# A change to a kernel

A Trainium2 kernel in raw Bass. Each change is traced through the code before it is run; then its result is given, and at the end why.

## The inputs

From the reference program:

~~~python
D_MODEL = 1024
BATCH = 1
SEQ = 1024
DEPTH = 1
GRID_W = 64
CTX_LEN = 256
N_BRANCH = 4
CONF_D = 512
CONF_K = 31
SSD_D = 768
SSD_HEADS = 12
SSD_HEAD_DIM = 64
SSD_GROUPS = 4
SSD_HPG = SSD_HEADS // SSD_GROUPS
SSD_STATE = 128
SSD_CONV_K = 3
SSD_CHUNK = 128
SSD_BC = SSD_GROUPS * SSD_STATE
SSD_XBC = SSD_D + 2 * SSD_BC
SSD_PROJ = SSD_D + SSD_XBC + 2 * SSD_HEADS
HY_D = 512
HY_ORDER = 2
HY_SHORT_K = 3
HY_EMB = 33
HY_BANDS = (HY_EMB - 1) // 2
HY_HID = 64
HY_N_FILT = HY_ORDER * 2 * HY_D
HY_MIN_DECAY = math.log(1e-2) / 1.5
HY_MAX_DECAY = math.log(1e-2) / 0.3
SC_D = 512
SC_K = 3
OFF_A = 0
OFF_B = OFF_A + 2 * CONF_D
OFF_C = OFF_B + SSD_PROJ
OFF_D = OFF_C + 3 * HY_D
OFF_G = OFF_D + 3 * SC_D
PROJ_TOTAL = OFF_G + N_BRANCH * D_MODEL
MOE_GROUPS = 4
MOE_EPG = 8
MOE_EXPERTS = MOE_GROUPS * MOE_EPG
MOE_TOP_K = 2
MOE_FF = 512
MOE_BLOCK = 128
DN_ALPHA = (2 * DEPTH) ** 0.25
DN_BETA = (8 * DEPTH) ** -0.25
LN_EPS = 1e-5
F32 = jnp.float32
~~~

The reference program's inputs, by name, type and shape:

~~~text
x: float32 [1, 1024, 1024]
c: float32 [1, 1024]
ctx: float32 [1, 256, 1024]
c_ctx: float32 [1024]
w_mod: float32 [1, 1024, 6144]
b_mod: float32 [1, 6144]
ln_g: float32 [1, 2, 1024]
ln_b: float32 [1, 2, 1024]
w_in: float32 [1, 1024, 10776]
conf_dw_w: float32 [1, 31, 512]
conf_dw_b: float32 [1, 512]
conf_ln_g: float32 [1, 512]
conf_ln_b: float32 [1, 512]
ssd_conv_w: float32 [1, 3, 1792]
ssd_conv_b: float32 [1, 1792]
ssd_a_log: float32 [1, 2, 12]
ssd_dt_bias: float32 [1, 2, 12]
ssd_d: float32 [1, 12]
ssd_norm_g: float32 [1, 768]
hy_short_w: float32 [1, 3, 1536]
hy_short_b: float32 [1, 1536]
hy_w1: float32 [1, 33, 64]
hy_b1: float32 [1, 64]
hy_w2: float32 [1, 64, 64]
hy_b2: float32 [1, 64]
hy_freq: float32 [1, 2, 64]
hy_w3: float32 [1, 64, 2048]
hy_bias: float32 [1, 2, 512]
sc_conv_w: float32 [1, 3, 512]
w_branch_a: float32 [1, 512, 1024]
w_branch_b: float32 [1, 768, 1024]
w_branch_c: float32 [1, 512, 1024]
w_branch_d: float32 [1, 512, 1024]
w_out: float32 [1, 1024, 1024]
rt_group_w: float32 [1, 1024, 4]
rt_group_b: float32 [1, 4]
rt_expert_w: float32 [1, 1024, 32]
rt_expert_b: float32 [1, 32]
ex_w_gate: float32 [1, 32, 1024, 512]
ex_w_up: float32 [1, 32, 1024, 512]
ex_w_down: float32 [1, 32, 512, 1024]
~~~

## The kernel

This version passes the check below. Parts that the changes do not touch are left out, as marked.

~~~python
import math
from dataclasses import dataclass
from contextlib import ExitStack, contextmanager
import numpy as np
import concourse.bass as bass
from concourse import mybir
F32 = mybir.dt.float32
F32R = mybir.dt.float32r
I32 = mybir.dt.int32
ALU = mybir.AluOpType
ACT = mybir.ActivationFunctionType
AX = mybir.AxisListType
P = 128
D = 1024
T = 1024
KT = D // P
# ... lines 17 to 29 left out
HY_D = 512
# ... lines 31 to 48 left out
HALF_C = HY_D // CH_HALVES
# ... lines 50 to 63 left out
    at, first = 0, {}
# ... lines 65 to 70 left out
EARLY = 2 * KT
# ... lines 72 to 77 left out
OFF_D = OFF_C + 3 * HY_D
# ... lines 79 to 83 left out
COLS = {
    "b_mod": EARLY, "hy_b1": 1, "hy_b2": 1, "hy_f1": 1, "hy_f2": 1,
# ... lines 86 to 93 left out
CONSTS = {
    "ident": P, "upto": P, "from": P, "before": P, "iota": P,
# ... lines 96 to 98 left out
    at, out = 0, {}
# ... lines 100 to 103 left out
COL_AT, N_COLS = places(COLS)
ROW_AT, N_ROWS = places(ROWS)
CONST_AT, N_CONSTS = places(CONSTS)
def shape_constants():
# ... lines 108 to 111 left out
    put("ident", np.eye(P))
# ... lines 113 to 127 left out
    deltas = np.abs(np.linspace(math.log(1e-2) / 1.5, math.log(1e-2) / 0.3, 4 * HY_D, dtype=np.float32))
# ... lines 129 to 154 left out
    kt, n = w.shape[0] // P, w.shape[1] // P
# ... lines 156 to 162 left out
        self.eng, self.sem, self.start, self.steps = eng, sem, 0, 0
# ... lines 164 to 171 left out
        before, steps = self.start, self.steps
# ... lines 173 to 181 left out
class Ring:
    def __init__(self, nc, ctx):
        self.nc = nc
        self.buf = ctx.enter_context(nc.sbuf_tensor("ring", [P, RING, KT * P], F32))
        self.rest = twin(nc, "ring", [P, RING, KT * P])
        self.landed = [ctx.enter_context(nc.semaphore(f"ring_landed{s}")) for s in range(RING)]
        self.freed = ctx.enter_context(nc.semaphore("ring_freed"))
# ... lines 189 to 192 left out
        at = 0
# ... lines 194 to 200 left out
    def load(self, sp, item, slot, src):
        sp.wait_ge(self.freed, item + 1)
        sp.dma_start(self.buf[:, slot, 0:src.shape[-1]], src).then_inc(self.landed[slot], 16)
# ... lines 204 to 216 left out
                for slot in range(RING):
                    self.load(sp, j * RING + (base + RING + slot), slot, source(j + 1, slot))
        turn = count // RING
        if count % RING:
            for slot in range(RING):
                if slot < count % RING:
                    self.load(sp, base + turn * RING + slot, slot, source(turn, slot))
                else:
                    sp.wait_ge(self.freed, base + turn * RING + slot + 1)
                    sp.sem_inc(self.landed[slot], 16)
        if n + 1 < len(self.segments):
            base, count, source, _ = self.segments[n + 1]
            for slot in range(RING):
                self.load(sp, base + slot, slot, source(0, slot))
    def arrived(self, pe, base, turn, slot):
        pe.wait_ge(self.landed[slot], turn * 16 + (base // RING + 1) * 16)
    def done(self, item):
        return item + RING + 1
class Kernel:
    def __init__(self, nc, a, ctx):
        self.nc, self.a = nc, a
        self.ring = Ring(nc, ctx)
        sb = self.resident(ctx)
        self.uT = sb("uT", [P, KT, T])
        self.uT_rest = twin(nc, "uT", [P, KT, T])
        self.spare = sb("spare", [P, KT, T])
        self.uT_upper = twin(nc, "uT_upper", [P, KT, T])
        self.cols = sb("cols", [P, N_COLS])
        self.consts = sb("consts", [P, N_CONSTS])
        self.ones = sb("ones", [P, P])
        self.mod = sb("mod", [P, EARLY, 2])
        self.ccs = sb("ccs", [P, KT, 2])
        self.norm = sb("norm", [P, 2, 2 * HY_D // P])
        self.ps = ctx.enter_context(nc.psum_tensor("ps", [P, 8, 512], F32))
    def resident(self, ctx):
        return lambda name, shape, dt=F32: ctx.enter_context(self.nc.sbuf_tensor(f"sb_{name}", shape, dt))
    def col(self, name, i=0, n=1):
        at = COL_AT[name][0] + i
        return self.cols[:, at:at + n]
    def const(self, name, i=0, n=None):
        at, end = CONST_AT[name]
        return self.consts[:, at + i:end if n is None else at + i + n]
    def row(self, name):
        at, end = ROW_AT[name]
        return self.a["rows"][0, at:end].partition_broadcast(P)
    @contextmanager
    def stage(self, name):
        nc, sems = self.nc, []
        with ExitStack() as ctx:
            def sb(n, shape, dt=F32):
                return ctx.enter_context(nc.sbuf_tensor(f"{name}_{n}", shape, dt))
            def sem(n):
                s = nc.alloc_semaphore(f"{name}_{n}")
                sems.append(s)
                return s
            yield sb, sem
            nc.clear_and_free_semaphores(sems)
            nc.all_engine_barrier()
    def split_product(self, slot, upper, x_rest, x_upper, out, cols, kt=KT, ready=None):
        lo, hi = cols
        for k in range(kt):
            weights = slice(k * P, (k + 1) * P)
            if ready is not None:
                ready(k)
            w = upper[:, slot % upper.shape[1], weights]
            parts = ((w, x_upper), (w, x_rest), (self.ring.rest[:, slot, weights], x_upper))
            for n, (weight, x) in enumerate(parts):
                last = self.nc.tensor.matmul(out, weight, x[:, k, lo:hi], start=(k == 0 and n == 0),
                                             stop=(k == kt - 1 and n == 2))
        return last
    def split(self, v, ch, x, upper, rest, ready):
        ch.step(self.nc.vector.tensor_copy(upper, x))
        ch.wait()
        self.nc.vector.tensor_tensor(rest, x, upper.bitcast(F32), ALU.subtract).then_inc(ready, 1)
    def product(self, slot, rhs, out, cols, kt=KT):
        for k in range(kt):
            last = self.nc.tensor.matmul(out, self.ring.buf[:, slot, k * P:(k + 1) * P],
                                         rhs[:, k, cols[0]:cols[1]], start=(k == 0), stop=(k == kt - 1))
        return last
# ... lines 296 to 305 stand in the diff
    with k.stage("front") as (sb, sem):
        sb("arena", [P, 25 * kilo // 4])
        def at(name, kb, shape, dt=F32):
            return placed(nc, f"front_{name}", shape, dt, base_at + int(kb * kilo))
        even, odd = at("even", 0, [P, TT, 2, HY_D]), at("odd", 32, [P, TT, 2, HY_D])
        mag_sum = at("mag_sum", 64, [P, 2, 2, HY_D])
# ... lines 312 to 318 stand in the diff
        spec = at("spec", 72, [P, 2, RADIX, HY_D])
        upper = at("upper", 104, [P, 2, KT * P], F32R)
        window = k.uT[:, :, :].rearrange("p (b k) t -> p b (k t)", b=4)
        filt = k.spare[:, 4:6, :].rearrange("p b (d c) -> p b d c", d=2)
        mags = k.spare[:, 6:8, :].rearrange("p b (d c) -> p b d c", d=2)
        flat = scratch[:, :, :].rearrange("p k t -> p (k t)")
        spot = 2 * (T + 2)
        line = flat[:, 0:spot].rearrange("p (b t) -> p b t", b=2)
        conv = flat[:, spot:spot + 2 * T].rearrange("p (b t) -> p b t", b=2)
        shaped = flat[:, spot + 2 * T:spot + 4 * T].rearrange("p (b t) -> p b t", b=2)
        cc_in, feat_in, w3_in, consts_in, deltas_in, silu_c = (sem(x) for x in (
            "cc_in", "feat_in", "w3_in", "consts_in", "deltas_in", "silu_c"))
        pre_ready, arg_ready, hid_ready = sem("pre_ready"), sem("arg_ready"), sem("hid_ready")
        filt_mm, filt_read, window_ready = sem("filt_mm"), sem("filt_read"), sem("window_ready")
# ... lines 333 to 338 stand in the diff
            "sums_mm", "second_ready", "sums_read", "spec_ready"))
        stored, last_stored = [sem("stored0"), sem("stored1")], sem("last_stored")
        cast, w_split, blank, lined, hy_dve, convolved, shaped_ready, turned_mm, turned_ready = (sem(x) for x in (
            "cast", "w_split", "blank", "lined", "hy_dve", "convolved", "shaped_ready", "turned_mm", "turned_ready"))
        mod_base = ring.claim(EARLY)
        dft_base = ring.claim(len(units))
        hy_base = ring.claim(n_hy)
        def split_at(n):
            return {2: (0, 1), 3: (2,), 4: (3, 4), 5: (5,), 6: (6, 7)}.get(n, ())
        def store(eng, n, done):
            kt, comp, o = units[n]
            eng.wait_ge(spec_ready, 2 * n + 2)
            for h in range(CH_HALVES):
                eng.dma_start(a["spectra"][(o * CH_HALVES + h) * KTILES + kt, :, comp, :, :],
                              spec[:, n % 2, :, h * HALF_C:(h + 1) * HALF_C]).then_inc(done, 16)
        def stored_all(eng):
            for b in range(2):
                eng.wait_ge(stored[b], 2 * 16 * len(range(b, len(units) - 1, 2)))
            eng.wait_ge(last_stored, 2 * 16)
        def sums_done(eng, n):
            if n % HY_ORDER:
                eng.wait_ge(ring.freed, ring.done(dft_base + n))
            else:
                eng.wait_ge(sums_mm, n // HY_ORDER + 1)
        def banks(m):
            return 2 * (m % 2)
        with nc.Block() as block:
            @block.sync
            def _(sp):
                sp.dma_start(cc[:, :, :], a["ccT"]).then_inc(cc_in, 16)
                for dst, src in ((featT[:, :], a["featT"]), (w1[:, :], a["hy_w1"]), (k.cols[:, :], a["cols"]),
                                 (w2[:, :], a["hy_w2"])):
                    sp.dma_start(dst, src).then_inc(feat_in, 16)
                sp.dma_start(w3[:, :], a["hy_w3"]).then_inc(w3_in, 16)
                sp.dma_start(k.consts[:, :], a["consts"]).then_inc(consts_in, 16)
                sp.dma_start(deltas[:, :], a["neg_deltas"][0].partition_broadcast(P)).then_inc(deltas_in, 16)
                sp.dma_start(bias[:, :, :].rearrange("p o c -> p (o c)"),
                             a["rows"][:, ROW_AT["hy_bias"][0]:ROW_AT["hy_bias"][1]]).then_inc(bias_in, 16)
                ring.stream(sp)
                sp.wait_ge(filt_read, len(halves))
                sp.dma_start(k.uT[:, :, :], a["xT"].rearrange("(k p) t -> p k t", p=P)).then_inc(x_in, 16)
                ring.stream(sp)
                store(sp, len(units) - 1, last_stored)
                ring.stream(sp)
                stored_all(sp)
            @block.tensor
            def _(pe):
                def modulation(m):
                    slot = m % RING
                    ring.arrived(pe, mod_base, m // RING, slot)
# ... lines 389 to 396 stand in the diff
                        pe.wait_ge(filt_read, n - 1)
                    for d in range(2):
                        for q in (n, n + 1):
                            t, o = halves[q]
                            h, spot = t // 4, t % 4 * P
                            part = slice(h * HY_HID, (h + 1) * HY_HID)
                            row = 2 * o + d
                            mm = nc.tensor.matmul(ps[:, 2 * (q % 3) + d, :], hid[part, 1, spot:spot + P],
                                                  w3[part, row * HY_D:(row + 1) * HY_D], start=True, stop=True)
                            if d:
                                mm.then_inc(filt_mm, 1)
                def block_sum(n, bank, slot, first, of):
                    kt, comp, o = units[n]
                    for i, t in enumerate(of):
                        mm = nc.tensor.matmul(ps[:, 4 * (n % 2) + bank, :],
                                              ring.buf[:, slot, (first + i) * P:(first + i + 1) * P],
                                              (even, odd)[comp][:, t, o, :], start=(i == 0), stop=(i == len(of) - 1))
                    return mm
                def norms():
                    pe.wait_ge(summed, len(halves) + 1)
                    pe.wait_ge(ones_set, 1)
                    for o in range(HY_ORDER):
                        for d in range(2):
                            nc.tensor.matmul(ps[0:1, 4 + o, :], k.ones[:, 0:1], mag_sum[:, o, d, :],
                                             start=(d == 0), stop=(d == 1))
                        for m in range(HM):
                            for d in range(2):
                                mm = nc.tensor.matmul(ps[:, 7, o * HM + m:o * HM + m + 1],
                                                      mag_sum[:, o, d, m * P:(m + 1) * P], k.ones[:, 0:1],
                                                      start=(d == 0), stop=(d == 1))
                    mm.then_inc(norm_mm, 1)
                def project(m):
                    pe.wait_ge(w_split, m + 1)
                    if m == 0:
                        pe.wait_ge(u_split, KT)
                        pe.wait_ge(sums_read, len(units) - 1)
                    if m >= 2:
                        pe.wait_ge(lined, m - 1)
                    for h, cols in enumerate(HALVES):
                        mm = k.split_product(m % RING, upper, k.uT_rest, k.uT_upper, ps[:, banks(m) + h, :], cols)
                    mm.then_inc(ring.freed, 1)
                def turn(m):
                    pe.wait_ge(shaped_ready, m + 1)
                    if m < 2:
                        pe.wait_ge(sums_read, len(units))
                    else:
                        pe.wait_ge(turned_ready, m - 1)
                    for c in range(CHUNKS):
                        spot = RADIX * P * (c % PER_R)
                        tokens = slice(spot + c // PER_R, spot + RADIX * P, RADIX)
                        mm = nc.tensor.transpose(ps[:, 4 + banks(m) + c // 4, (c % 4) * P:(c % 4 + 1) * P],
                                                 shaped[:, m % 2, tokens], k.const("ident"))
                    mm.then_inc(turned_mm, 1)
                pe.wait_ge(feat_in, 64)
                for h, (lo, hi) in enumerate(HALVES):
# ... lines 452 to 466 stand in the diff
                m = AHEAD
                for j, more in enumerate(AFTER_PAIR):
                    filters(2 * j)
                    for _ in range(more):
# ... lines 471 to 480 stand in the diff
                    if n == 0:
                        pe.wait_ge(folded, 2 * len(halves))
                    elif n == 1:
                        pe.wait_ge(norm_read, 3)
                        pe.wait_ge(mod_done, 1)
                    else:
                        pe.wait_ge(sums_read, n - 1)
                    if n == 2:
                        pe.wait_ge(bias_added, 1)
                    ring.arrived(pe, dft_base, n // RING, slot)
                    block_sum(n, 1, slot, 2, (4, 5))
                    block_sum(n, 0, slot, 0, (0, 1))
                    mm = block_sum(n, 2, slot, 4, (2, 3, 6, 7))
                    if last:
                        mm.then_inc(ring.freed, 1)
                    if n == 0:
                        norms()
                    ring.arrived(pe, dft_base, n // RING, slot + 1)
                    block_sum(n, 3, slot + 1, 0, (2, 3, 6, 7)).then_inc(ring.freed if last else sums_mm, 1)
                for m in range(n_hy):
                    project(m)
                    if m:
                        turn(m - 1)
                turn(n_hy - 1)
            @block.scalar
# ... lines 506 to 518 stand in the diff
                    nc.scalar.activation(window[:, i % 4, :], deltas[:, :], ACT.Exp,
                                         scale=k.const("t01", tiles[i], 1)).then_inc(window_ready, 1)
                done_after = [AHEAD + sum(AFTER_PAIR[:j + 1]) for j in range(len(AFTER_PAIR))]
                act.wait_ge(consts_in, 16)
                act.wait_ge(deltas_in, 16)
                decay(0)
                decay(1)
                two = 0
                while 2 * two + 1 < AHEAD:
                    modulated_rows(two)
                    two += 1
                for n in range(len(halves)):
                    act.wait_ge(filt_ready, n + 1)
                    if n >= 2:
                        act.wait_ge(summed, n)
                    nc.scalar.activation(mags[:, n % 2, :, :], filt[:, n % 2, :, :], ACT.Abs).then_inc(mags_ready, 1)
                    if n % 2 == 0 and 2 + n // 2 < TT:
                        decay(2 + n // 2)
                    if n % 2:
                        while 2 * two + 1 < done_after[n // 2]:
                            modulated_rows(two)
                            two += 1
                for n in range(len(units)):
                    sums_done(act, n)
                    if n >= 2:
                        act.wait_ge(sums_read, n - 1)
                    nc.scalar.copy(second[:, n % 2, :], ps[:, 4 * (n % 2) + 1, :]).then_inc(second_ready, 1)
                    for kt in split_at(n):
                        act.wait_ge(x_in, 16)
                        act.wait_ge(mod_done, 1)
                        nc.scalar.activation(k.uT[:, kt, :], k.uT[:, kt, :], ACT.Identity, bias=k.mod[:, kt, 0:1],
                                             scale=k.mod[:, 8 + kt, 0:1]).then_inc(modulated, 1)
                        act.wait_ge(modulated, kt + 1)
                        nc.scalar.copy(k.uT_upper[:, kt, :], k.uT[:, kt, :]).then_inc(u_cast, 1)
                    if n == len(units) - 2:
                        for m in range(2):
                            split_weights(k, act, None, hy_base, m, upper, cast, w_split)
                def evacuate_turned(m):
                    act.wait_ge(turned_mm, m + 1)
                    if m == 0:
                        stored_all(act)
                    nc.scalar.copy(q_tok[:, :, m * P:(m + 1) * P],
                                   ps[:, 4 + banks(m):6 + banks(m), :].rearrange("p b (c m) -> p (b c) m", m=P)
                                   ).then_inc(turned_ready, 1)
                for m in range(n_hy):
                    act.wait_ge(ring.freed, ring.done(hy_base + m))
                    if m >= 2:
                        act.wait_ge(convolved, m - 1)
                    else:
                        act.wait_ge(blank, 1)
                    nc.scalar.copy(line[:, m % 2, 1:T + 1],
                                   ps[:, banks(m):banks(m) + 2, :].rearrange("p b n -> p (b n)")).then_inc(lined, 1)
                    if m + 2 < n_hy:
                        split_weights(k, act, None, hy_base, m + 2, upper, cast, w_split)
                    if m:
                        evacuate_turned(m - 1)
                    act.wait_ge(convolved, m + 1)
                    if m >= 2:
                        act.wait_ge(turned_mm, m - 1)
                    if m < 2 * HY_D // P:
                        scale, offset = k.norm[:, 0, m:m + 1], k.norm[:, 1, m:m + 1]
                    else:
                        scale, offset = 1.0, k.col("hy_short_b", m)
                    nc.scalar.activation(shaped[:, m % 2, :], conv[:, m % 2, :], ACT.Identity,
                                         bias=offset, scale=scale).then_inc(shaped_ready, 1)
# ... lines 584 to 589 stand in the diff
                    pool.wait_ge(summed, n + 1)
                    nc.gpsimd.tensor_tensor(mag_sum[:, o, :, :], mag_sum[:, o, :, :], mags[:, n % 2, :, :],
                                            ALU.add).then_inc(summed, 1)
                for n in range(len(units) - 1):
                    store(pool, n, stored[n % 2])
            @block.vector
            def _(v):
                tt = nc.vector.tensor_tensor
                ch = Chain(v, filter_dve)
                nc.vector.memset(k.ones[:, :], 1.0).then_inc(ones_set, 1)
                v.wait_ge(feat_in, 64)
                for layer, (b, f) in enumerate((("hy_b1", "hy_f1"), ("hy_b2", "hy_f2"))):
                    v.wait_ge(pre_ready, layer + 1)
                    ch.step(nc.vector.tensor_scalar(arg[:, :], ps[:, layer, :], k.col(b), k.col(f), ALU.add, ALU.mult))
                    ch.wait()
                    ch.step(nc.vector.tensor_scalar(whole[:, :], arg[:, :], 1 / (2 * math.pi), ROUND,
                                                    ALU.mult, ALU.add))
                    ch.wait()
                    ch.step(nc.vector.tensor_scalar(whole[:, :], whole[:, :], ROUND, None, ALU.subtract))
                    for part in (TWO_PI_1, TWO_PI_2, TWO_PI_3):
                        ch.wait()
                        ch.step(nc.vector.scalar_tensor_tensor(out=arg[:, :], in0=whole[:, :], scalar=-part,
                                                               in1=arg[:, :], op0=ALU.mult, op1=ALU.add))
# ... lines 613 to 618 stand in the diff
                    v.wait_ge(window_ready, spot + 1)
                    if n >= 2:
                        v.wait_ge(mags_ready, n - 1)
                        v.wait_ge(folded, 2 * (n - 1))
                    tt(mine, ps[:, 2 * (n % 3):2 * (n % 3) + 2, :],
                       window[:, spot % 4, 2 * o * HY_D:2 * (o + 1) * HY_D].rearrange("p (d c) -> p d c", d=2),
                       ALU.mult).then_inc(filt_read, 1)
                    v.wait_ge(filt_read, n + 1)
                    if t == 0:
                        nc.vector.tensor_scalar(mine[:, 1, :], mine[:, 1, :], k.const("not_first", 0, 1), None,
                                                ALU.mult).then_inc(filt_ready, 1)
                        v.wait_ge(filt_ready, n + 1)
                    else:
                        v.sem_inc(filt_ready, 1)
                    for dst, op in ((even, ALU.add), (odd, ALU.subtract)):
                        tt(dst[:, t, o, :], mine[:, 0, :], mine[:, 1, :], op).then_inc(folded, 1)
                v.wait_ge(folded, 2 * len(halves))
                v.wait_ge(mod_turned, 1)
                ch.step(tt(k.mod[:, :, :], ps[:, 6, 0:2 * EARLY].rearrange("p (m r) -> p m r", r=2),
                           k.col("b_mod", 0, EARLY).unsqueeze(2).broadcast_to([P, EARLY, 2]), ALU.add))
                ch.wait()
                nc.vector.tensor_scalar(k.mod[:, 8:16, :], k.mod[:, 8:16, :], 1.0, None, ALU.add).then_inc(mod_done, 1)
                ch = Chain(v, spec_dve)
                v.wait_ge(norm_mm, 1)
                v.wait_ge(bias_in, 16)
                nc.vector.reciprocal(k.norm[:, 0, :], ps[:, 7, 0:2 * HM]).then_inc(norm_read, 1)
                tt(bias[:, :, :], bias[:, :, :], ps[0:1, 4:6, :], ALU.mult).then_inc(norm_read, 1)
                v.wait_ge(norm_read, 2)
                tt(k.norm[:, 1, :], k.norm[:, 0, :], k.col("hy_short_b", 0, 2 * HM), ALU.mult).then_inc(norm_read, 1)
                tt(even[0:1, 0, :, :], even[0:1, 0, :, :], bias[:, :, :], ALU.add).then_inc(bias_added, 1)
                for n in range(len(units)):
                    b = n % 2
                    v.wait_ge(second_ready, n + 1)
                    for q, op in enumerate((ALU.add, ALU.subtract)):
                        ch.step(tt(pair[:, q, :], ps[:, 4 * b, :], second[:, b, :], op))
                    ch.wait()
                    if n >= 2:
                        v.wait_ge(stored[b], 2 * 16 * (n // 2))
                    tt(spec[:, b, 0:2, :], pair[:, :, :], ps[:, 4 * b + 2:4 * b + 4, :], ALU.add).then_inc(spec_ready, 1)
                    tt(spec[:, b, 2:4, :], pair[:, :, :], ps[:, 4 * b + 2:4 * b + 4, :], ALU.subtract).then_inc(spec_ready, 1)
                    v.wait_ge(spec_ready, 2 * n + 2)
                    v.sem_inc(sums_read, 1)
                    for kt in split_at(n):
                        v.wait_ge(u_cast, kt + 1)
                        tt(k.uT_rest[:, kt, :], k.uT[:, kt, :], k.uT_upper[:, kt, :].bitcast(F32),
                           ALU.subtract).then_inc(u_split, 1)
                    if n == len(units) - 2:
                        for m in range(2):
                            split_weights(k, None, v, hy_base, m, upper, cast, w_split)
                ch = Chain(v, hy_dve)
                nc.vector.memset(line, 0.0).then_inc(blank, 1)
                for m in range(n_hy):
                    src, dst = line[:, m % 2, :], conv[:, m % 2, :]
                    tap = [k.col("hy_short_w", m * 3 + i) for i in range(3)]
                    v.wait_ge(lined, m + 1)
                    if m >= 2:
                        v.wait_ge(shaped_ready, m - 1)
                    ch.step(nc.vector.tensor_scalar(dst, src[:, 0:T], tap[0], None, ALU.mult))
                    ch.wait()
                    ch.step(nc.vector.scalar_tensor_tensor(out=dst, in0=src[:, 1:T + 1], scalar=tap[1], in1=dst,
                                                           op0=ALU.mult, op1=ALU.add))
                    ch.wait()
                    nc.vector.scalar_tensor_tensor(out=dst, in0=src[:, 2:T + 2], scalar=tap[2], in1=dst,
                                                   op0=ALU.mult, op1=ALU.add).then_inc(convolved, 1)
                    if m + 2 < n_hy:
                        split_weights(k, None, v, hy_base, m + 2, upper, cast, w_split)
def host_arrays(x, c, ctx, c_ctx, w_mod, b_mod, ln_g, ln_b, w_in, conf_dw_w, conf_dw_b, conf_ln_g, conf_ln_b,
                ssd_conv_w, ssd_conv_b, ssd_a_log, ssd_dt_bias, ssd_d, ssd_norm_g, hy_short_w, hy_short_b,
                hy_w1, hy_b1, hy_w2, hy_b2, hy_freq, hy_w3, hy_bias, sc_conv_w, w_branch_a, w_branch_b,
                w_branch_c, w_branch_d, w_out, rt_group_w, rt_group_b, rt_expert_w, rt_expert_b,
                ex_w_gate, ex_w_up, ex_w_down):
    w = w_in[0]
    tall = {
        "b_mod": as_cols(b_mod[0, 0:2 * D]),
        "ssd_conv_w": as_cols(ssd_conv_w[0]), "ssd_conv_b": as_cols(ssd_conv_b[0]),
        "ssd_norm_g": as_cols(ssd_norm_g[0]),
        "hy_short_w": as_cols(hy_short_w[0]), "hy_short_b": as_cols(hy_short_b[0]),
        "conf_dw_w": as_cols(conf_dw_w[0]), "conf_dw_b": as_cols(conf_dw_b[0]),
        "conf_ln_g": as_cols(conf_ln_g[0]), "conf_ln_b": as_cols(conf_ln_b[0]),
# ... lines 698 to 742 left out
def split_weights(k, act, v, base, m, upper, cast, w_split):
    nc, ring = k.nc, k.ring
    slot = m % RING
    if act is not None:
# ... lines 747 to 749 left out
        nc.scalar.copy(upper[:, m % upper.shape[1], :], ring.buf[:, slot, :]).then_inc(cast, 1)
    if v is not None:
        v.wait_ge(cast, m + 1)
        nc.vector.tensor_tensor(ring.rest[:, slot, :], ring.buf[:, slot, :],
# ... lines 754 to 762 left out
def stage_ssd_project(k, dt, scratch):
    nc, a, ring, ps = k.nc, k.a, k.ring, k.ps
# ... lines 765 to 777 left out
    with k.stage("xbc") as (sb, sem):
# ... lines 779 to 827 left out
        with nc.Block() as block:
# ... lines 829 to 842 left out
            def _(pe):
# ... lines 844 to 860 left out
                def turn_raw():
                    pe.wait_ge(raw_ready, 2)
                    for c in range(n):
                        mm = nc.tensor.transpose(ps[:, 6, c * H2:(c + 1) * H2], raw[:, c * P:(c + 1) * P],
                                                 k.const("ident")[0:H2, 0:H2])
                    mm.then_inc(raw_turned, 1)
                def cumulative():
                    pe.wait_ge(decay_ready, 1)
                    for d, tri in enumerate(("upto", "from")):
                        nc.tensor.matmul(cum_at[d], k.const(tri), log_decay[:, :, d, :], start=True, stop=True)
                    nc.tensor.matmul(total_at, k.ones[:, :], heads(log_decay), start=True, stop=True).then_inc(cum_mm, 1)
                def turn_cumulative():
                    pe.wait_ge(turned_ready, reads_until(convs + 1))
                    for f in range(2):
                        mm = nc.tensor.transpose(ps[0:CUMS, 6, f * P:(f + 1) * P],
                                                 cum[:, f * CHUNKS // 2:(f + 1) * CHUNKS // 2, :, :].rearrange(
                                                     "p c d h -> p (c d h)"), k.const("ident"))
                    mm.then_inc(cum_turned, 1)
                def turn(m):
# ... lines 880 to 887 left out
                    for c in range(CHUNKS):
                        mm = nc.tensor.transpose(ps[:, 6 + c // 4, (c % 4) * P:(c % 4 + 1) * P],
                                                 shaped[:, m % 2, c * P:(c + 1) * P], k.const("ident"))
                    if with_ctx(m):
                        for c in range(CTX_CHUNKS):
                            mm = nc.tensor.transpose(ps[:, banks(m) + 2, CTX + c * P:CTX + (c + 1) * P],
                                                     shaped[:, m % 2, ctx_at + c * P:ctx_at + (c + 1) * P],
                                                     k.const("ident"))
# ... lines 896 to 908 left out
            def _(act):
# ... lines 910 to 945 left out
                for m in range(1, items):
# ... lines 947 to 949 left out
                    if is_conv(m):
# ... lines 951 to 970 left out
                        nc.scalar.activation(shaped[:, b, 0:size], conv[:, b, 0:size], ACT.Silu,
                                             bias=k.col("ssd_conv_b", m - 1)).then_inc(shaped_ready, 1)
                    else:
                        free_shaped(m)
                        nc.scalar.activation(shaped[:, b, 0:T], both, ACT.Silu).then_inc(shaped_ready, 1)
# ... lines 976 to 1066 left out
def stage_scan(k, dt, merged):
    nc, a, ps = k.nc, k.a, k.ps
    half, PAIR = SSD_D // 2, 2 * P
    FIRST, DEEP = 11, 4
    with k.stage("scan") as (sb, sem):
# ... lines 1072 to 1100 left out
        def at(name, c, d, lo=0, hi=HEADS):
            return dt[name][:, c, d, lo:hi]
# ... lines 1103 to 1116 left out
        with nc.Block() as block:
# ... lines 1118 to 1174 left out
            def _(pe):
# ... lines 1176 to 1206 left out
                def skipped(n, q):
                    pe.wait_ge(skip_ready, n + 1)
                    nc.tensor.matmul(ps[:, 3 + q, 0:half], k.const("ident"), skip[:, q * half:(q + 1) * half],
# ... lines 1210 to 1252 left out
            def _(act):
                nc.scalar.copy(eye[:, :], k.const("ident")).then_inc(rounded, 1)
# ... lines 1255 to 1273 left out
            def _(v):
# ... lines 1275 to 1279 left out
                for d, kept in enumerate(("upto", "from")):
                    nc.vector.tensor_scalar(never[:, d, :].rearrange("p (e t) -> p e t", e=2),
                                            k.const(kept).unsqueeze(1).broadcast_to([P, 2, P]), 1.0, BIG, ALU.subtract,
# ... lines 1283 to 1350 left out
def merge_part(k, name, sem, upper, y_upper, gates, prod, yT, yT_rest, kt, merged, norm=None, late=None, kept=0):
    nc, ring, ps, a = k.nc, k.ring, k.ps, k.a
# ... lines 1353 to 1399 left out
    def tensor_program(pe, free):
        def turn(i):
# ... lines 1402 to 1406 left out
            for m in range(y_chan):
                mm = nc.tensor.transpose(ps[:, gate_bank(i) + m // 4, (m % 4) * P:(m % 4 + 1) * P],
                                         gated[:, i % 2, m * P:(m + 1) * P], k.const("ident"))
# ... lines 1410 to 1472 left out
    def split_items(v, i):
        ch = chain[0]
        for part in range(2):
# ... lines 1476 to 1483 left out
            k.split(v, ch, ring.buf[:, slot, cols], upper[:, slot, cols], ring.rest[:, slot, cols], w_split)
# ... lines 1485 to 1487 left out
    def vector_program(v, y_done, ahead):
# ... lines 1489 to 1517 left out
        def late_modulation(i):
            for q in range(LATE):
# ... lines 1520 to 1524 left out
                nc.vector.scalar_tensor_tensor(out=late[:, q, :], in0=piece[q], scalar=k.ccs[:, i, 0:1],
# ... lines 1526 to 1555 left out
def stage_mixers(k, y_cT, y_cT_rest, merged):
    nc = k.nc
    chan_b, tiles_a, tiles_c = SSD_D // P, CONF_D // P, HY_D // P
# ... lines 1559 to 1563 left out
        def at(name, kb, shape, dt=F32):
            return placed(nc, f"mix_{name}", shape, dt, low + kb * kilo)
# ... lines 1566 to 1617 left out
def hyena_stages(k, y_cT, work, work_rest):
    base_at = k.nc.sbuf_base - 4 * (KT * T + HY_D // P * T)
    with ExitStack() as ctx:
        q_tok = k.resident(ctx)("q_tok", [P, TT, 3 * HY_D])
        q_rest = twin(k.nc, "q_tok", [P, TT, 3 * HY_D])
        stage_front(k, q_tok, work, base_at)
        stage_long_conv(k, q_tok, q_rest, y_cT, work, work_rest)
def stage_long_conv(k, q_tok, q_rest, y_cT, work, work_rest):
    nc, a, ring, ps = k.nc, k.a, k.ring, k.ps
# ... lines 1627 to 1632 left out
    with k.stage("lc") as (sb, sem):
# ... lines 1634 to 1649 left out
        for at in (HY_D, HY_D + HALF_C):
# ... lines 1651 to 1655 left out
        with nc.Block() as block:
# ... lines 1657 to 1675 left out
            def _(pe):
                def front(o, h, kt):
# ... lines 1678 to 1682 left out
                    for q, pair in enumerate(((2, 3), (0, 1))):
# ... lines 1684 to 1686 left out
                        for i, r in enumerate(pair):
                            if r == GATE_BANK and u:
                                pe.wait_ge(gate_read, u)
                            for comp in range(2):
                                for mt in range(PER_R):
                                    at = (i * PER_R + mt) * 2 + comp
                                    mm = nc.tensor.matmul(ps[:, r, half(comp)], ring.buf[:, slot, at * P:(at + 1) * P],
# ... lines 1694 to 1696 left out
                def back(o, h, kt):
# ... lines 1698 to 1701 left out
                    for q, pair in enumerate(((0, 1), (2, 3))):
# ... lines 1703 to 1705 left out
                        for i, r in enumerate(pair):
                            for mt in range(PER_R):
                                for comp in range(2):
                                    at = (i * PER_R + mt) * 2 + comp
                                    mm = nc.tensor.matmul(ps[:, 4 + r, half(mt)], ring.buf[:, slot, at * P:(at + 1) * P],
# ... lines 1711 to 1730 left out
                def turn(m):
# ... lines 1732 to 1738 left out
                    for t in range(TT):
                        mm = nc.tensor.transpose(ps[:, 2 * (m % 2) + t // 4, (t % 4) * P:(t % 4 + 1) * P],
                                                 q_tok[:, t, m * P:(m + 1) * P], k.const("ident"))
# ... lines 1742 to 1750 left out
            def _(act):
                def cast_gate(g):
# ... lines 1753 to 1758 left out
                    nc.scalar.copy(homes[g][0], ring.buf[:, slot, :].rearrange("p (k m) -> p k m", k=KT)
# ... lines 1760 to 1772 left out
                for m in range(HY_D // P):
# ... lines 1774 to 1780 left out
            def _(v):
# ... lines 1782 to 1786 left out
                def rest_gate(g):
# ... lines 1788 to 1790 left out
                    tt(rest, ring.buf[:, slot, :].rearrange("p (k m) -> p k m", k=KT), upper.bitcast(F32),
# ... lines 1792 to 1836 left out
                def gate(o, h):
                    for r in range(RADIX):
                        tiles = slice(r * PER_R, (r + 1) * PER_R)
                        v.wait_ge(ring.freed, ring.done(back_at[unit(o, h, KTILES - 1)] + r // 2))
                        at = (o + 1) * HY_D + h * HALF_C
# ... lines 1842 to 1857 left out
def conformer_part(k, sem, upper, y_aT, y_dT, room):
    nc, ring, ps = k.nc, k.ring, k.ps
# ... lines 1860 to 1911 left out
    def scalar_program(act):
# ... lines 1913 to 1940 left out
        for t in range(tiles):
            act.wait_ge(scaled, t + 1)
            nc.scalar.activation(y_aT[:, t, :], y_aT[:, t, :], ACT.Silu, bias=k.col("conf_ln_b", t),
# ... lines 1944 to 1952 left out
        tt = nc.vector.tensor_tensor
# ... lines 1954 to 2064 left out
        sem, count = ((cg_ready, tiles), (xv_read, tiles), (bg_read, tiles), (var_ready, 1))[q]
# ... lines 2066 to 2114 left out
    at, views = 0, {}
# ... lines 2116 to 2133 left out
def stage_experts(k, rows, weights, plan, merged, merged_rest, early_in):
    nc, a, ps = k.nc, k.a, k.ps
# ... lines 2136 to 2139 left out
    CH, SLOT_N, AHEAD = 6, 4, 16
    BATCH_N, QUARTERS = 4, 4
    with k.stage("ex") as (sb, sem):
# ... lines 2143 to 2177 left out
        own, miss, cand, before, top = (rt[n] for n in ("own", "miss", "cand", "before", "top"))
# ... lines 2179 to 2190 left out
        iota = k.const("iota")
# ... lines 2192 to 2240 left out
        with nc.Block() as block:
            @block.sync
            def _(sp):
# ... lines 2244 to 2257 left out
                def load_block(i, b, e):
                    for m, name in enumerate(("ex_g", "ex_u", "ex_d")):
                        sp.wait_ge(used, i * CH + (AHEAD - 2 * CH + 2 * m + 2))
# ... lines 2261 to 2309 left out
            def _(pe):
# ... lines 2311 to 2330 left out
                def turn(t):
# ... lines 2332 to 2334 left out
                    for kt in range(KT):
                        mm = nc.tensor.transpose(ps[:, 4 + kt // 4, (kt % 4) * P:(kt % 4 + 1) * P],
                                                 u[:, t, kt * P:(kt + 1) * P], k.const("ident"))
# ... lines 2338 to 2358 left out
                def ranks(lo, hi):
# ... lines 2360 to 2362 left out
                    return nc.tensor.matmul(where, k.const("before"), chosen[:, lo:hi, :].rearrange("p t e -> p (t e)"),
# ... lines 2364 to 2376 left out
                pe.sem_inc(used, AHEAD)
                def turn_x(b):
                    for kt in range(KT):
                        mm = nc.tensor.transpose(ps[:, 2 + kt // 4, (kt % 4) * P:(kt % 4 + 1) * P],
                                                 x[:, b, kt * P:(kt + 1) * P], k.const("ident"))
                    mm.then_inc(x_mm, 1)
                def turn_hid(h, bank):
                    for f in range(2):
                        at = 2 * h + f
                        mm = nc.tensor.transpose(ps[:, bank, f * P:(f + 1) * P], hid[:, at * P:(at + 1) * P],
                                                 k.const("ident"))
# ... lines 2388 to 2430 left out
            def _(act):
# ... lines 2432 to 2464 left out
                def cast_chunk(i, b, j, m):
                    act.wait_ge(w_in[m // 2][b], j * 16 + 16)
                    act.wait_ge(used, i * CH + (m + AHEAD - SLOT_N + 1))
# ... lines 2468 to 2477 left out
                nc.scalar.preload_act_table(ACT.Silu)
# ... lines 2479 to 2482 left out
                def y_take(i):
                    act.wait_ge(used, i * CH + AHEAD)
# ... lines 2485 to 2487 left out
                def body(i, b, j):
# ... lines 2489 to 2498 left out
                    act.wait_ge(used, i * CH + (AHEAD + 2))
                    nc.scalar.activation(act_g[:, :], ps[:, 0, :], ACT.Silu).then_inc(g_ready, 1)
# ... lines 2501 to 2509 left out
            def _(v):
# ... lines 2511 to 2545 left out
                def pick(lo, hi):
# ... lines 2547 to 2581 left out
                for t in range(TT):
# ... lines 2583 to 2600 left out
                    if t == BATCH_N + 1:
                        pick(0, BATCH_N)
# ... lines 2603 to 2605 left out
                pick(BATCH_N, TT - 1)
                sum_before(BATCH_N + 1, TT)
                take_logits(TT - 1)
                pick(TT - 1, TT)
# ... lines 2610 to 2653 left out
                tt(of_block[:, :, :], of_block[:, :, :].bitcast(F32), hot_at(k.const("assign"), SLOTS),
# ... lines 2655 to 2681 left out
                def multiply(i, h, bank):
                    v.wait_ge(g_ready, i + 1)
                    v.wait_ge(used, i * CH + (AHEAD + 3 + h))
# ... lines 2685 to 2704 left out
def stage_combine(k, rows, weights, merged, early_in):
    nc, a, ps = k.nc, k.a, k.ps
    with k.stage("cb") as (sb, sem):
# ... lines 2708 to 2720 left out
        with nc.Block() as block:
# ... lines 2722 to 2745 left out
            def _(act):
                for t in range(TT):
                    for r in range(2):
                        nc.scalar.activation(diag[:, r, t, :], k.const("ident"), ACT.Copy,
# ... lines 2750 to 2796 left out
def weight_segments(a):
# ... lines 2798 to 2806 left out
    for step, at in STEP_AT.items():
# ... lines 2808 to 2821 left out
    return [whole("w_mod", EARLY), whole("dft", UNITS), whole("w_hy", 3 * HY_D // P), ("conv", CONV_ITEMS, conv_source),
            whole("w_ssd", 1 + SSD_CONV + SSD_D // P), ("merge_c", 2 * KT - KEPT, merge_c), merge("b", 1),
            whole("w_conf", 2 * CONF_D // P), whole("w_sc", 3 * SC_D // P), merge("a", 0), merge("d", 3)]
def build_program(nc, a):
# ... lines 2826 to 2828 left out
    with ExitStack() as ctx:
        k = Kernel(nc, a, ctx)
        k.ring.plan([(n, source, name not in ("conv", "merge_c")) for name, n, source in weight_segments(a)])
        merged = k.resident(ctx)("merged", [P, KT, T])
        merged_rest = twin(nc, "merged", [P, KT, T])
        with ExitStack() as branches:
            y_cT = k.resident(branches)("y_cT", [P, HY_D // P, T])
            y_cT_rest = twin(nc, "y_cT", [P, HY_D // P, T])
# ... lines 2837 to 2853 left out
~~~

## The check

Each version is built for the chip and then run in the instruction-level simulator with its race detector on. The run must end, and the outputs must be finite and agree with the reference within bounds. A version can fail by a data race, a semaphore race, a deadlock, NaN or inf, wrong values, a read of memory that it has not written, or a refusal by the build. The simulator fills memory that was never written with NaN and refuses most reads of bytes that still belong to an earlier tile.

## Change 1, to the kernel above

~~~diff
--- before.py
+++ after.py
@@ -296,10 +296,11 @@
 def stage_front(k, q_tok, scratch, base_at):
     nc, a, ring, ps = k.nc, k.a, k.ring, k.ps
     kilo = 1024
-    HM = HY_D // P
+    HM, COLS = HY_D // P, 32
+    QUADS = P // COLS
     tiles = [t for pair in zip(range(TT // 2), range(TT // 2, TT)) for t in pair]
     halves = [(tiles[2 * j + s], o) for j in range(TT // 2) for o in range(2) for s in range(2)]
-    AFTER_PAIR = (1, 1, 2, 2, 2, 1, 1, 2)
+    AFTER_PAIR = (2, 2, 2, 2, 2, 2, 2, 0)
     AHEAD = EARLY - sum(AFTER_PAIR)
     units = [(kt, comp, o) for kt in range(KTILES) for comp in (1, 0) for o in range(HY_ORDER)]
     n_hy = 3 * HY_D // P
@@ -312,7 +313,8 @@
         w3, deltas = at("w3", 72, [P, 4 * HY_D]), at("deltas", 80, [P, 4 * HY_D])
         arg, whole, hid = at("arg", 88, [P, T // 2]), at("whole", 90, [P, T // 2]), at("hid", 92, [P, 2, T // 2])
         second, pair = at("second", 96, [P, 2, HY_D]), at("pair", 100, [P, 2, HY_D])
-        mod_rows = at("mod_rows", 104, [2, EARLY * P])
+        mod_rows = at("mod_rows", 104, [P, EARLY * P])
+        cc_wide, pick2, pick = at("cc_wide", 122, [P, KT, COLS]), at("pick2", 123, [P, 2, 2]), at("pick", 123.25, [P, 2])
         featT, bias = at("featT", 112, [HY_EMB, T]), at("bias", 116, [1, HY_ORDER, HY_D])
         w1, w2 = at("w1", 120, [HY_EMB, HY_HID]), at("w2", 120.25, [P, HY_HID])
         cc = at("cc", 120.5, [P, KT, 2])
@@ -333,6 +335,7 @@
         filt_ready, folded, mags_ready, summed = sem("filt_ready"), sem("folded"), sem("mags_ready"), sem("summed")
         ones_set, filter_dve, mod_read, mod_turned, mod_done = (sem(x) for x in (
             "ones_set", "filter_dve", "mod_read", "mod_turned", "mod_done"))
+        wide_blank, picked = sem("wide_blank"), sem("picked")
         bias_in, x_in, modulated, u_cast, u_split = (sem(x) for x in ("bias_in", "x_in", "modulated", "u_cast", "u_split"))
         norm_mm, spec_dve, norm_read, bias_added = sem("norm_mm"), sem("spec_dve"), sem("norm_read"), sem("bias_added")
         sums_mm, second_ready, sums_read, spec_ready = (sem(x) for x in (
@@ -389,8 +392,10 @@
                     if m >= 4 and m % 2 == 0:
                         pe.wait_ge(mod_read, m // 2 - 1)
                     for kt in range(KT):
-                        mm = nc.tensor.matmul(ps[0:2, 6 + m // 2 % 2, (m % 2) * P:(m % 2 + 1) * P], k.ccs[:, kt, :],
-                                              ring.buf[:, slot, kt * P:(kt + 1) * P], start=(kt == 0), stop=(kt == KT - 1))
+                        q = kt % QUADS
+                        mm = nc.tensor.matmul(ps[q * COLS:(q + 1) * COLS, 6 + m // 2 % 2, (m % 2) * P:(m % 2 + 1) * P],
+                                              cc_wide[:, kt, :], ring.buf[:, slot, kt * P:(kt + 1) * P],
+                                              start=(kt < QUADS), stop=(kt >= KT - QUADS))
                     mm.then_inc(ring.freed, 1)
                 def filters(n):
                     if n + 1 >= 3:
@@ -452,15 +457,13 @@
                     mm = nc.tensor.matmul(ps[h * HY_HID:(h + 1) * HY_HID, 0, :], w1[:, :], featT[:, lo:hi],
                                           start=True, stop=True)
                 mm.then_inc(pre_ready, 1)
-                pe.wait_ge(silu_c, 1)
-                modulation(0)
-                modulation(1)
+                pe.wait_ge(silu_c, 2)
                 pe.wait_ge(hid_ready, 1)
                 for h in range(2):
                     part = slice(h * HY_HID, (h + 1) * HY_HID)
                     mm = nc.tensor.matmul(ps[part, 1, :], w2[part, :], hid[part, 0, :], start=True, stop=True)
                 mm.then_inc(pre_ready, 1)
-                for m in range(2, AHEAD):
+                for m in range(AHEAD):
                     modulation(m)
                 pe.wait_ge(hid_ready, 2)
                 pe.wait_ge(w3_in, 16)
@@ -471,10 +474,10 @@
                         modulation(m)
                         m += 1
                 pe.wait_ge(mod_read, EARLY // 2)
-                pe.wait_ge(consts_in, 16)
+                pe.wait_ge(picked, 2)
                 for m in range(EARLY):
-                    mm = nc.tensor.transpose(ps[:, 6, 2 * m:2 * m + 2], mod_rows[:, m * P:(m + 1) * P],
-                                             k.const("ident")[0:2, 0:2])
+                    mm = nc.tensor.matmul(ps[:, 6, 2 * m:2 * m + 2], mod_rows[:, m * P:(m + 1) * P], pick[:, :],
+                                          start=True, stop=True)
                 mm.then_inc(mod_turned, 1)
                 for n in range(len(units)):
                     slot, last = 2 * (n // HY_ORDER % 2), n % HY_ORDER == HY_ORDER - 1
@@ -506,13 +509,15 @@
             def _(act):
                 act.wait_ge(cc_in, 16)
                 nc.scalar.activation(k.ccs[:, :, :], cc[:, :, :], ACT.Silu).then_inc(silu_c, 1)
+                act.wait_ge(wide_blank, 1)
+                nc.scalar.activation(cc_wide[:, :, 0:2], cc[:, :, :], ACT.Silu).then_inc(silu_c, 1)
                 for layer in range(2):
                     act.wait_ge(arg_ready, layer + 1)
                     nc.scalar.activation(hid[:, layer, :], arg[:, :], ACT.Sin).then_inc(hid_ready, 1)
                 def modulated_rows(two):
                     act.wait_ge(ring.freed, ring.done(mod_base + 2 * two + 1))
                     nc.scalar.copy(mod_rows[:, 2 * two * P:2 * (two + 1) * P],
-                                   ps[0:2, 6 + two % 2, 0:2 * P]).then_inc(mod_read, 1)
+                                   ps[:, 6 + two % 2, 0:2 * P]).then_inc(mod_read, 1)
                 def decay(i):
                     if i >= 4:
                         act.wait_ge(filt_read, 4 * (i // 2) - 5 + i % 2)
@@ -584,6 +589,7 @@
                 evacuate_turned(n_hy - 1)
             @block.gpsimd
             def _(pool):
+                nc.gpsimd.memset(cc_wide[:, :, :], 0.0).then_inc(wide_blank, 1)
                 nc.gpsimd.memset(mag_sum[:, :, :, :], 0.0).then_inc(summed, 1)
                 for n, (t, o) in enumerate(halves):
                     pool.wait_ge(mags_ready, n + 1)
@@ -613,6 +619,11 @@
                     ch.wait()
                     nc.vector.tensor_scalar(arg[:, :], arg[:, :], 3.1415925, -3.1415925, ALU.min,
                                             ALU.max).then_inc(arg_ready, 1)
+                v.wait_ge(consts_in, 16)
+                corner = k.const("ident").rearrange("p (a b c) -> p a b c", a=2, b=2)
+                tt(pick2[:, :, :], corner[:, :, 0, 0:2], corner[:, :, 1, 0:2], ALU.add).then_inc(picked, 1)
+                v.wait_ge(picked, 1)
+                tt(pick[:, :], pick2[:, 0, :], pick2[:, 1, :], ALU.add).then_inc(picked, 1)
                 for n, (t, o) in enumerate(halves):
                     mine, spot = filt[:, n % 2, :, :], tiles.index(t)
                     v.wait_ge(filt_mm, n + 1)
~~~

### Trace

1. The diff, in order.
- Constants: local `COLS = 32`, `QUADS = 4`. `AFTER_PAIR` becomes seven 2s and a 0, so `AHEAD` becomes 16 - 14 = 2 (it was 4).
- Layout: `mod_rows` grows from 2 to 128 partitions at 104 KiB. `cc_wide` is at 122, `pick2` at 123, `pick` at 123.25.
- Semaphores `wide_blank` and `picked` are added.
- `modulation`: eight matmuls go to four 32-row quadrants of bank 6 or 7.
- PE: the early `modulation(0)` and `modulation(1)` move after the second layer, and the silu wait becomes 2.
- PE: the transposes become matmuls with `pick`, and `consts_in` is replaced by `picked`.
- ACT: a second Silu into `cc_wide`, and the copy covers all 128 partitions.
- Pool: a memset of `cc_wide`. Vector: `pick2`, then `pick`.

2. Local names. `COLS` shadows the module's `COLS` inside `stage_front` only. `k.col` uses `COL_AT`, built at module level, and no printed line in the function needs the dictionary. Closed.

3. Address overlap. `mod_rows` takes 16*128*4 = 8 KiB per partition, 104 to 112. `pair` ends at 104 and `featT` begins at 112. `upper` shares 104 to 112 and is first written at unit `len(units) - 2`. ACT gets there only after `sums_done` for that unit, which PE signals after the `pick` matmuls that read `mod_rows`. The Vector engine only reads `upper`, after `cast`. The wider tile shares the old tile's byte range, so the ordering covers the new partitions too.

4. The three new places. `cc_wide` is 8*32*4 = 1 KiB, 122 to 123; `pick2` is 16 B and `pick` 8 B, ending at 123.26. Does the arena hold them? `base_at` is 48 KiB below the base at entry and `q_tok` adds 8*1536*4 = 48 KiB, so the arena begins at 96. It is 25 KiB and ends at 121. The new tiles therefore lie past it. Does anything live there? The only `sb` call of this stage is the arena, and the allocations print as nested contexts, so no other live tensor is above it. Total: ring 16 (if `RING` is 4), uT 32, spare 32, merged 32, y_cT 16, q_tok 48 and arena 25 make 201 KiB, plus several KiB of columns and constants. The overrun adds 2.26 KiB. The Trainium skill's SBUF page gives about 208 KiB usable. The lengths of `COLS` and `CONSTS` and the body of `placed` are left out, so the total cannot be finished. This stays a residual risk, without a shown conflict.

5. Initialization of `cc_wide`. Pool zeroes all of it and increments `wide_blank`. ACT waits for 1, then writes columns 0:2, with `cc_in` already awaited. PE waits `silu_c` >= 2; both increments come from ACT, so 2 means both Silus are complete. Columns 2 to 31 are zero. `k.ccs` is still written for later stages.

6. Accumulation. For m = 0, kt = 0..3 start quadrants 0..3 in bank 6, columns 0:128; kt = 4..7 have start False and add to the same quadrants. Does the start at kt = 1 wipe kt = 0's bits? The Trainium skill's PSUM page says a start clears bank by written quadrants, and groups in different quadrants are independent. The outputs are exactly 32 rows at 0, 32, 64 and 96, so nothing is wiped. m = 1 starts in columns 128:256 of the same bank after m = 0's groups have ended; clearing bits leaves data. Column-tile starts at those partitions are legal by the tensor page. The row tile is the same throughout, so no row-tile collision exists. All 128 rows are written before ACT copies them.

7. Bank reuse. m = 4 returns to bank 6 and waits `mod_read` >= 1, the copy of two = 0. m = 6 waits 2, for bank 7. m = 14 waits 6, and two = 5 was the last reader of bank 7. The filters use banks 0 to 5 only. No collision.

8. ACT's schedule against PE's. `done_after` is 4, 6, 8, 10, 12, 14, 16, 16. Before the loop, 1 < 2 gives row pair 0, and 3 < 2 stops. At n = 1 pair 1 is taken (3 < 4), at n = 3 pair 2, at n = 13 pair 7; n = 15 takes none. That is eight increments, equal to `EARLY // 2`.

9. Deadlock question. Pair 0 waits for m = 1, which PE now issues after `hid_ready` >= 1; both Sins precede that copy on ACT, so there is no cycle. Vector also reaches `pre_ready` 2 without modulation. Middle trip: at j = 3 PE runs m = 8, 9 and needs `mod_read` >= 3, pair 2. ACT takes it at n = 3, which needs `filters(2)` at j = 1 and m = 5 freed, also at j = 1. Last: j = 6 runs m = 14, 15 and needs pair 5, taken at n = 9, whose filters ran at j = 4. `filters(12)` needs `filt_read` >= 11; Vector's halves up to 10 need `mags_ready` up to 9, and ACT at n = 9 waits only for m = 11, issued at j = 4. The decay for spot 5 is issued at n = 6, ahead of its first use at half 9. No cycle.

10. The selector. `ident` is split as columns 64a + 32b + c. `pick2[p,a,r]` is 1 at p = 64a+r or 64a+32+r; summing over a gives 1 at r, 32+r, 64+r and 96+r. The product sums the four partials of row r for each column, as intended. `picked` goes to 1, is awaited, then to 2; PE waits 2. Vector waited for `consts_in` first and PE never feeds that semaphore. Both inputs of each add begin at partition 0.

11. Removed wait. PE uses `ident` later, in `turn`. Its `consts_in` wait is gone, but `picked` >= 2 comes after Vector's wait for 16, so order passes through.

12. The `pick` matmuls write bank 6, columns 0:32, each a whole start/stop group, after `mod_read` >= 8. Vector reads them after `mod_turned`. Unit 1 needs bank 6 and waits `mod_done`; the norms use 4, 5 and 7. Float32 sums of four terms keep the values near the old ones.

13. Forecast. The riskiest accesses are the open accumulation groups sharing a bank, closed by `q * COLS:(q + 1) * COLS` landing on whole quadrants, and the tiles placed past the arena, for which no live owner appears. The second leaves some chance of a space refusal or stray overlap. The likely result is a pass.

Verdict before the run: it passes the check (chance of passing: 80 in 100).

### Result

The version passed the check. It also gave the right result on a Trainium2 chip.

## Why change 1 passed

A near version failed with a data race:

~~~text
PsumBankConflict: PSUM bank conflict (core 0): PE WRITE(ps) and the earlier Activation READ(ps) both use PSUM bank 6, partitions 0-31, and nothing orders them: the earlier instruction is Activation instruction #7 and engine PE is only synchronized with Activation instructions through #4.
Prior Instruction I-1343 : ACT TensorCopy wait:S[ring_freed]>=6 out=[dt.float32@front_mod_rows_65_set:[[2048, 128], [1, 256]]] in=[dt.float32@ps_set+3072:[[4096, 128], [1, 256]]]  update:S[front_mod_read]++1
[cut]
~~~

From that version to this one:

~~~diff
--- before.py
+++ after.py
@@ -301,5 +301,5 @@
     tiles = [t for pair in zip(range(TT // 2), range(TT // 2, TT)) for t in pair]
     halves = [(tiles[2 * j + s], o) for j in range(TT // 2) for o in range(2) for s in range(2)]
-    AFTER_PAIR = (3, 3, 3, 2, 2, 1, 0, 0)
+    AFTER_PAIR = (2, 2, 2, 2, 2, 2, 2, 0)
     AHEAD = EARLY - sum(AFTER_PAIR)
     units = [(kt, comp, o) for kt in range(KTILES) for comp in (1, 0) for o in range(HY_ORDER)]
@@ -394,5 +394,5 @@
                     for kt in range(KT):
                         q = kt % QUADS
-                        mm = nc.tensor.matmul(ps[q * COLS:(q + 1) * COLS, 6, (m % 4) * P:(m % 4 + 1) * P],
+                        mm = nc.tensor.matmul(ps[q * COLS:(q + 1) * COLS, 6 + m // 2 % 2, (m % 2) * P:(m % 2 + 1) * P],
                                               cc_wide[:, kt, :], ring.buf[:, slot, kt * P:(kt + 1) * P],
                                               start=(kt < QUADS), stop=(kt >= KT - QUADS))
@@ -518,5 +518,5 @@
                     act.wait_ge(ring.freed, ring.done(mod_base + 2 * two + 1))
                     nc.scalar.copy(mod_rows[:, 2 * two * P:2 * (two + 1) * P],
-                                   ps[:, 6, two % 2 * 2 * P:(two % 2 + 1) * 2 * P]).then_inc(mod_read, 1)
+                                   ps[:, 6 + two % 2, 0:2 * P]).then_inc(mod_read, 1)
                 def decay(i):
                     if i >= 4:
~~~

The easiest place to break was the reuse of modulation banks while ACT drains them. `ps[q * COLS:(q + 1) * COLS, 6 + m // 2 % 2, (m % 2) * P:(m % 2 + 1) * P]` sends m = 0, 1 to bank 6 and m = 2, 3 to bank 7. From m = 4, `if m >= 4 and m % 2 == 0:` with `pe.wait_ge(mod_read, m // 2 - 1)` makes PE wait for the copy that last read the bank: 1 at m = 4, 2 at m = 6, 6 at m = 14. The rule, from the PSUM page and the message: accesses to one bank and quadrant by two engines must be ordered, whatever columns they touch.

The near version kept that guard but wrote every m to bank 6 with `(m % 4) * P`. Its message shows an ACT read at `ps_set+3072` (6 * 512), 256 columns, after `S[ring_freed]>=6`: row pair 0. The PE write is not named by id; it is likely the first matmul of m = 2, which writes columns 256:384 in partitions 0-31. No wait on `mod_read` exists before m = 4. Disjoint columns did not help.

Inside one bank, the quadrant groups hold because each start clears only the 32-partition quadrant written, and the outputs begin at 0, 32, 64 and 96.

The trace in hindsight. The forecast was right. Step 7 decided it: the bank alternation and the waits 1, 2 and 6 recount correctly. Step 6 covers the quadrant starts, and steps 8 and 9 the eight copies.

Step 9 is false in "ACT at n = 9 waits only for m = 11": it also waits `filt_ready` >= 10 and `summed` >= 9. Both come from halves already computed by j = 4, so its conclusion of no cycle stands.

Step 4's total rested on left-out lengths and on `placed`. The pass settles that doubt for the check: the build accepted the tiles at 122 to 123.26 KiB, past the arena's end at 121, and no overlap was reported.

To carry over. When matmul outputs that another engine drains are re-placed in PSUM, recount for each early iteration which bank it writes and whether the wait covers that bank's last reader; disjoint columns in one bank and quadrant give no protection.
